# A change to a kernel

A Trainium2 kernel in Tile for eight cores. Each change is traced through the code before it is run; then its result is given, and at the end why.

## The inputs

From the reference program:

~~~python
D_MODEL = 1024
BATCH = 1
SEQ = 1024
DEPTH = 1
CONV_WIDTH = D_MODEL // 2
RWKV_WIDTH = D_MODEL - CONV_WIDTH
RWKV_HEAD = 64
RWKV_HEADS = RWKV_WIDTH // RWKV_HEAD
CONV_K = 31
DECAY_LORA = 64
A_LORA = 64
GATE_LORA = 160
D_FF = 2816
FFN_CONV_K = 3
N_RWKV_IN = 3 * RWKV_WIDTH + DECAY_LORA + A_LORA + GATE_LORA
N_IN = 2 * CONV_WIDTH + N_RWKV_IN
RWKV_SPLITS = (RWKV_WIDTH, 2 * RWKV_WIDTH, 3 * RWKV_WIDTH,
               3 * RWKV_WIDTH + DECAY_LORA, 3 * RWKV_WIDTH + DECAY_LORA + A_LORA)
RMS_EPS = 1e-6
LN_EPS = 1e-5
LNX_EPS = 64e-5
kernel_name = 'hymba_conformer_rwkv7_convffn_adaln'
~~~

The reference program's inputs, by name, type and shape, before any split over the cores:

~~~text
x: bfloat16 [1, 1024, 1024]
c: bfloat16 [1, 1024]
ada_w: bfloat16 [1, 1024, 6144]
ada_b: bfloat16 [1, 6144]
mix_pre_g: bfloat16 [1, 1024]
mix_post_g: bfloat16 [1, 1024]
w_in: bfloat16 [1, 1024, 2848]
conv_dw_w: bfloat16 [1, 31, 512]
conv_dw_b: bfloat16 [1, 512]
conv_ln_g: bfloat16 [1, 512]
conv_ln_b: bfloat16 [1, 512]
rwkv_mu: bfloat16 [1, 1824]
w0: bfloat16 [1, 512]
w2: bfloat16 [1, 64, 512]
a0: bfloat16 [1, 512]
a2: bfloat16 [1, 64, 512]
g2: bfloat16 [1, 160, 512]
k_k: bfloat16 [1, 512]
k_a: bfloat16 [1, 512]
r_k: bfloat16 [1, 8, 64]
lnx_g: bfloat16 [1, 512]
lnx_b: bfloat16 [1, 512]
w_out: bfloat16 [1, 1024, 1024]
ffn_pre_g: bfloat16 [1, 1024]
ffn_post_g: bfloat16 [1, 1024]
w_up: bfloat16 [1, 1024, 5632]
ffn_dw_w: bfloat16 [1, 3, 5632]
ffn_dw_b: bfloat16 [1, 5632]
w_down: bfloat16 [1, 2816, 1024]
~~~

## The kernel

This version passes the check below. Parts that the changes do not touch are left out, as marked.

~~~python
import numpy as np
import ml_dtypes
import concourse.tile as tile
import concourse.bass as bass
from concourse import mybir
from concourse.libnrt import PhysicalAddress
from concourse.replica_groups import get_dma_mask_from_physical, logical_to_physical_core_id
BF = mybir.dt.bfloat16
F32 = mybir.dt.float32
AF = mybir.ActivationFunctionType
OP = mybir.AluOpType
A8 = ("core_a", "core_b", "hbm")
GROUP = [list(range(8))]
NT = 22
HALF = 11
LOG2 = 0.6931471805599453
def input_shard_spec():
    return {"ada_w": (None, A8, None), "c": (None, A8)}
def _consts():
    p = np.arange(128)
    s = p % 64
    t = np.arange(64)
    ident = np.eye(128)
    bones = (p[:, None] // 64 == p[None, :] // 64).astype(np.float64)
# ... lines 25 to 33 left out
    ones = np.ones((128, 128))
    return np.concatenate([ident, bones, g1, g2, md, mo, ist, ones], axis=1).astype(ml_dtypes.bfloat16)
def kernel(tc, ins, outs):
    nc = tc.nc
    out = outs[0]
    V, S, G, T = nc.vector, nc.scalar, nc.gpsimd, nc.tensor
    NOSYNC = mybir.DependencyInfo(mybir.DependencyClass.NoSync, mybir.DependencyReason.DATA)
    after = {}
    class Ordered:
        def __init__(self, eng, key):
            self.eng, self.key = eng, key
        def __getattr__(self, name):
            f = getattr(self.eng, name)
            def call(*a, **kw):
                r = f(*a, **kw)
                if self.key in after:
                    tc.add_manual_dep(r.ins, after[self.key].ins.name, NOSYNC, reason="order")
                return r
            return call
    V, T, S = Ordered(V, "V"), Ordered(T, "T"), Ordered(S, "S")
    SYNC = mybir.DependencyInfo(mybir.DependencyClass.Sync, mybir.DependencyReason.DATA)
    const_np = _consts()
    const_d = nc.inline_tensor(const_np, name="kconst")
    flag_d = nc.inline_tensor(np.tile(np.array([[0, 1, 1, 1, 1, 1, 1, 1]], np.float32), (128, 1)), name="kflag")
    S.preload_act_table_set("natural_log_exp_and_others")
    big = tc.sbuf_pool(name="big", bufs=1)
    psp = tc.psum_pool(name="psp", bufs=1)
    big_p = big.__enter__()
    ps_p = psp.__enter__()
    PSB = {"A": 2, "Y": 2, "U": 1, "B": 3}
    def PS(shape=(128, 512), dt=F32, tag="A"):
        return ps_p.tile(list(shape), dt, tag=tag, bufs=PSB[tag], name="ps_" + tag)
    def mm(o, l, r, start=True, stop=True, **kw):
        return T.matmul(o, lhsT=l, rhs=r, start=start, stop=stop, **kw)
    def bc(ap, n):
        return ap.unsqueeze(2).broadcast_to([ap.shape[0], ap.shape[1], n])
    cst = big_p.tile([128, const_np.shape[1]], BF, name="cst")
    ident = cst[:, 0:128]
    bones = cst[:, 128:256]
# ... lines 73 to 77 left out
    ones = cst[:, 704:832]
    colA = big_p.tile([128, 128], F32, name="colA")
    colE = big_p.tile([128, 64], F32, name="colE")
    colC = big_p.tile([128, 136], F32, name="colC")
    colD = big_p.tile([128, 64], F32, name="colD")
    xT = big_p.tile([128, 8, 128], BF, name="xT")
    modR = big_p.tile([128, 32], F32, name="modR")
    wout = big_p.tile([128, 8, 1024], BF, tag="wout", name="wout")
    uyT = big_p.tile([128, 8, 128], BF, name="uyT")
    win = big_p.tile([128, 8, 2848], BF, tag="regA", name="win")
    ada_r = big_p.tile([128, 8, 2, 512], BF, tag="regB", name="ada_r")
    diag = big_p.tile([128, 4, 31, 128], BF, tag="regC", name="diag")
# ... lines 90 to 93 left out
    def t1k(shape=(128, 512), dt=BF):
        cnt[0] += 1
        return w.tile(list(shape), dt, tag="t1k", bufs=7, name=f"t1k_{cnt[0]}")
    def t2k(shape=(128, 512), dt=F32):
        cnt[0] += 1
        return w.tile(list(shape), dt, tag="t2k", bufs=6, name=f"t2k_{cnt[0]}")
# ... lines 100 to 102 left out
    ccol = w.tile([128, 1], BF, name="ccol")
# ... lines 104 to 110 left out
    flagt = w.tile([128, 8], F32, name="flagt")
    nc.scalar.dma_start(out=flagt[:], in_=flag_d[:, :])
    rA = w.tile([128, 128], BF, name="rA")
    rE = w.tile([64, 128], BF, name="rE")
    rB = w.tile([128, 128], BF, name="rB")
    rC = w.tile([128, 128], BF, name="rC")
    rD = w.tile([64, 128], BF, name="rD")
# ... lines 118 to 120 left out
    def rows(ap):
        return ap.rearrange("(r c) -> r c", c=128)
    small = []
    rowpos = {}
    def load_rows(t, tl, pos, name, n, src):
        rowpos[name] = (t, pos)
        small.append((tl[pos:pos + n, :], src))
        return pos + n
# ... lines 129 to 133 left out
    w2a2 = w.tile([128, 512], BF, name="w2a2")
    w0a0 = w.tile([1, 2, 512], BF, name="w0a0")
# ... lines 136 to 147 left out
    g2a = w.tile([128, 512], BF, name="g2a")
    g2b = w.tile([32, 512], BF, name="g2b")
# ... lines 150 to 155 left out
    small.append((rD[48:56, :], rows(ins["ffn_post_g"][0])))
    def cA(name, i=0):
        return cAr(name, 1, i)
    def cAr(name, n, i=0):
        t, q = rowpos[name]
        return (colA if t == "A" else colE)[:, q + i:q + i + n]
    def do_small(n):
        for _ in range(n):
            if small:
                o, i = small.pop(0)
                nc.sync.dma_start(out=o, in_=i)
    wv = ins["w_in"][0].rearrange("(k p) n -> p k n", p=128)
    bulk = []
    def crit():
        return tc.high_priority(offset=4000)
    def bulk_dma(o, i, depth=3):
        d = nc.sync.dma_start(out=o, in_=i)
        if len(bulk) >= depth:
            tc.add_manual_dep(d.ins, bulk[-depth].ins.name, SYNC, reason="pace")
        if bulk:
            tc.add_manual_dep(d.ins, bulk[-1].ins.name, NOSYNC, reason="order")
        bulk.append(d)
        return d
    RW = 1024
# ... lines 180 to 195 left out
    def load_up(t0, n, tag, hold=None, a0=0, a1=99, tl=None):
        if tl is None:
            tl = big_p.tile([128, 8, 2, n * 128], BF, tag=tag, name=f"wup{t0}")
        for a in range(a0, min(a1, n), 2):
            b = min(a + 2, n)
            for gv in range(2):
                base = gv * 2816 + t0 * 128
                d = bulk_dma(tl[:, :, gv, a * 128:b * 128], wuv[:, :, base + a * 128:base + b * 128])
                if hold is not None and a == a0:
                    tc.add_manual_dep(d.ins, hold.ins.name, SYNC, reason="hold")
        for i in range(n):
            wup[t0 + i] = (tl, i)
        return tl
    ev1 = w.tile([128, 8, 16], F32, name="ev1")
    ev2 = w.tile([128, 8, 32], F32, name="ev2")
    mnR = w.tile([128, 8, 128], BF, name="mnR")
    stR = w.tile([128, 8, 64], BF, name="stR")
    cctx = tc.collective(replica_groups=GROUP, shared_outs=[ev1[:], ev2[:], mnR[:], stR[:]], sems=4)
    cc = cctx.__enter__()
    epsc = w.tile([128, 4], F32, name="epsc")
# ... lines 216 to 219 left out
    mhalf = w.tile([128, 1], F32, name="mhalf")
    V.memset(mhalf[:], -0.5)
    eps6 = big_p.tile([128, 1], F32, name="eps6")
    V.memset(eps6[:], 1e-6)
    def sigmoid_steps(dst, src, tmp, post_bias=None):
        S.activation(tmp, src, AF.Exp, scale=-1.0)
        S.activation(tmp, tmp, AF.Ln, bias=1.0)
        if post_bias is None:
            return S.activation(dst, tmp, AF.Exp, scale=-1.0)
        return S.activation(dst, tmp, AF.Exp, scale=-1.0, bias=post_bias)
    cf = w.tile([128, 4], F32, name="cf")
    V.tensor_scalar(cf[:, 0:1], ccol[:], -40.0, None, OP.max)
    sigmoid_steps(cf[:, 1:2], cf[:, 0:1], cf[:, 2:3])
    csb = w.tile([128, 1], BF, name="csb")
# ... lines 234 to 237 left out
    mine1 = w.tile([128, 16], F32, name="mine1")
    V.tensor_copy(mine1[:], pm[:])
    cc.remote_dma_broadcast_einops(ev1[:], mine1[:], remote_sem=cc.sems[0], repeat="R p f -> S p R f")
    cc.wait_inc(cc.sems[0], 16, acquire=[ev1[:]])
    def cols(dst, src, n, on_act=False):
        pt = PS((128, 128), BF)
        T.transpose(pt[:, 0:n], src[0:n, :], ident[0:n, 0:n])
        if on_act:
            S.activation(dst[:, 0:n], pt[:, 0:n], AF.Copy)
        else:
            V.tensor_copy(dst[:, 0:n], pt[:, 0:n])
    def keep_warm(src, n):
        pw_ = PS()
        for _ in range(n):
            mm(pw_[:], ones, src)
# ... lines 253 to 255 left out
    ss = w.tile([128, 4], F32, name="ss")
    rst = w.tile([128, 4], F32, name="rst")
    flag = w.tile([128, 1], F32, name="flag")
# ... lines 259 to 277 left out
    colB = w.tile([128, 128], BF, name="colB")
    cols(colB, rB, 124, True)
    keep_warm(xn[:, 0:512], 3)
    modM = w.tile([128, 16], F32, name="modM")
    s1 = w.tile([128, 8], F32, name="s1")
    shf = w.tile([128, 8], F32, name="shf")
    hT = w.tile([128, 8, 160], BF, name="hT")
    hh = t1k((128, 8, 32))
    with crit():
        V.tensor_reduce(modM[:], ev1[:].rearrange("p r f -> p f r"), mybir.AxisListType.X, OP.add)
        V.tensor_tensor(modM[:], modM[:], cAr("ada_b", 16), OP.add)
        V.scalar_tensor_tensor(s1[:], modM[:, 8:16], 1.0, cAr("mix_pre_g", 8), OP.add, OP.mult)
        for k in range(8):
            if k % 2:
                S.activation(hT[:, k, 32:160], ptn[k % 2][:, k // 2, :], AF.Identity, scale=s1[:, k:k + 1], bias=modM[:, k:k + 1])
            else:
                V.tensor_scalar(hT[:, k, 32:160], ptn[k % 2][:, k // 2, :], s1[:, k:k + 1], modM[:, k:k + 1], OP.mult, OP.add)
        V.tensor_scalar(shf[:], modM[:, 0:8], flag[:], None, OP.mult)
        V.tensor_tensor(hh[:], pth[:], bc(s1[:], 32), OP.mult)
        V.tensor_tensor(hT[:, :, 0:32], hh[:], bc(shf[:], 32), OP.add)
    omu = w.tile([128, 15], F32, name="omu")
    V.tensor_scalar(omu[:], cAr("mu", 15), -1.0, 1.0, OP.mult, OP.add)
    def mkdiag(j):
        for a, b in ((0, 16), (16, 31)):
            G.tensor_tensor(diag[:, j, a:b, :], ident.unsqueeze(1).broadcast_to([128, b - a, 128]),
                            bc(colB[:, 0:124].rearrange("p (k j) -> p k j", j=4)[:, a:b, j], 128), OP.mult)
    for j in range(3):
        mkdiag(j)
    def proj(po, c0, m):
        for k in range(8):
            mm(po, win[:, k, c0:c0 + m], hT[:, k, :], start=(k == 0), stop=(k == 7))
    def shift(dst, po, mi, m=128):
        tmp = w.tile([128, 128], F32, tag="sht", bufs=3, name="sht")
        S.activation(tmp[0:m, :], po[0:m, 32:160], AF.Identity, scale=omu[0:m, mi:mi + 1])
        V.scalar_tensor_tensor(dst, po[0:m, 31:159], cA("mu", mi)[0:m, :], tmp[0:m, :], OP.mult, OP.add)
    rs = w.tile([128, 4, 128], BF, name="rs")
    ks = w.tile([128, 4, 128], BF, name="ks")
    vs = w.tile([128, 4, 128], BF, name="vs")
    def rkv_p(c0, h2, tag="A"):
        pp = PS((128, 2, 160), tag=tag)
        for i in range(2):
            proj(pp[:, i, :], c0 + (h2 * 2 + i) * 128, 128)
        return pp
    def rkv_s(pp, dst, m0, h2):
        for i in range(2):
            j = h2 * 2 + i
            shift(dst[:, j, :], pp[:, i, :], m0 + j)
    def rkv(dst, c0, m0, h2, tag="A"):
        rkv_s(rkv_p(c0, h2, tag), dst, m0, h2)
    uT = w.tile([128, 4, 160], BF, name="uT")
    pconv = PS((128, 4, 128), tag="Y")
    def u_proj_p(j, tag="A"):
        pu = PS((128, 2, 160), tag=tag)
        proj(pu[:, 0, :], j * 128, 128)
        proj(pu[:, 1, :], 512 + j * 128, 128)
        return pu
    def u_proj_s(j, pu):
        ug = w.tile([128, 160], F32, tag="ugt", bufs=3, name="ug")
        V.tensor_scalar(ug[:], pu[:, 1, :], -40.0, None, OP.max)
        us = w.tile([128, 160], F32, tag="ugt", bufs=3, name="us")
        sigmoid_steps(us[:], ug[:], ug[:])
        V.tensor_tensor(uT[:, j, :], pu[:, 0, :], us[:], OP.mult)
    uc = w.tile([128, 4, 128], BF, name="uc")
    def conv(j, q):
        for kk in range(8 * q, min(8 * q + 8, 31)):
            mm(pconv[:, j, :], diag[:, j, kk, :], uT[:, j, 2 + kk:2 + kk + 128], start=(kk == 0), stop=(kk == 30))
        if q == 3:
            S.activation(uc[:, j, :], pconv[:, j, :], AF.Identity, bias=cA("conv_dw_b", j))
    pl = PS((128, 3, 160))
    lor = t1k((128, 128), F32)
    lorb = t1k((128, 128))
    tn = t1k((128, 128), F32)
    tn2 = t1k((128, 128), F32)
    zw = t2k((128, 4, 128))
    za = t2k((128, 4, 128))
    cum = t2k((128, 512))
    cum8 = cum[:].rearrange("p (a b) -> p a b", b=64)
    scm = w.tile([128, 512], BF, name="scm")
    V.memset(scm[:], 1.0)
    V.memset(scm[:].rearrange("p (a b) -> p a b", b=64)[:, :, 0:1], 0.0)
    Eex = w.tile([128, 8, 65], BF, name="Eex")
    V.memset(Eex[:, :, 0:1], 1.0)
    Einv = w.tile([128, 4, 128], BF, name="Einv")
    Pend = w.tile([128, 8], F32, name="Pend")
    kx = t1k((128, 4, 128))
    sqk = t1k((128, 4, 128))
    inv = t2k((128, 512))
    invb = t1k((128, 4, 128))
    at = w.tile([128, 4, 128], BF, tag="at", bufs=1, name="at")
    kkn = t1k((128, 4, 128))
    bb = t1k((128, 4, 128))
    gd0 = w.tile([128, 128], F32, name="gd0")
    gd1 = w.tile([128, 128], F32, name="gd1")
    QR = [w.tile([128, 8, 64], BF, name=f"QR{q}") for q in range(2)]
    Bc = w.tile([128, 8, 64], BF, name="Bc")
    km = w.tile([128, 4, 128], BF, tag="km", bufs=1, name="km")
    k2 = w.tile([128, 4, 128], BF, name="k2")
    Kc = w.tile([128, 8, 64], BF, name="Kc")
    Bh = w.tile([128, 8, 64], BF, name="Bh")
    Kh = w.tile([128, 8, 64], BF, name="Kh")
    vc = w.tile([128, 4, 128], BF, tag="vc", bufs=1, name="vc")
    DiagP = w.tile([128, 8, 64], BF, name="DiagP")
    def v8(t):
        return t[:].rearrange("p a (c i) -> p (a c) i", c=2)
    with crit():
        proj(pl[:, 0, :], RW + 1536, 128)
        proj(pl[:, 1, :], RW + 1664, 128)
        proj(pl[0:32, 2, :], RW + 1792, 32)
        shift(lor[:], pl[:, 0, :], 12)
        V.tensor_scalar(tn[0:64, :], lor[0:64, :], 2.0, -40.0, OP.mult, OP.max)
        sigmoid_steps(tn2[0:64, :], tn[0:64, :], tn[0:64, :])
        V.tensor_scalar(lorb[0:64, :], tn2[0:64, :], 2.0, -1.0, OP.mult, OP.add)
        V.tensor_copy(lorb[64:128, :], lor[64:128, :])
# ... lines 391 to 396 left out
        for j in range(4):
            mm(pw[:, j, :], w0a0[0:1, 0, j * 128:(j + 1) * 128], ones[0:1, :], start=True, stop=False)
            mm(pw[:, j, :], w2a2[0:64, j * 128:(j + 1) * 128], lorb[0:64, :], start=False, stop=True)
        V.tensor_scalar(zw[:], pw[:], -40.0, None, OP.max)
        sigmoid_steps(zw[:], zw[:], zw[:], post_bias=mhalf[:])
        pa = PS((128, 4, 128))
        for j in range(4):
            mm(pa[:, j, :], w0a0[0:1, 1, j * 128:(j + 1) * 128], ones[0:1, :], start=True, stop=False)
            mm(pa[:, j, :], w2a2[64:128, j * 128:(j + 1) * 128], lorb[64:128, :], start=False, stop=True)
        V.tensor_scalar(za[:], pa[:], -40.0, None, OP.max)
        V.tensor_tensor_scan(cum[:], scm[:], zw[:].rearrange("p a b -> p (a b)"), 0.0, OP.mult, OP.add)
        for j in range(4):
            V.tensor_scalar(kx[:, j, :], ks[:, j, :], cA("k_k", j), None, OP.mult)
        V.tensor_tensor(sqk[:], kx[:], kx[:], OP.mult)
        S.activation(za[:], za[:], AF.Exp, scale=-1.0)
        S.activation(za[:], za[:], AF.Ln, bias=1.0)
        S.activation(at[:], za[:], AF.Exp, scale=-1.0)
        S.activation(Eex[:, :, 1:65], cum8, AF.Exp, scale=-1.0)
        S.activation(Einv[:].rearrange("p a b -> p (a b)"), cum[:], AF.Exp)
    with crit():
        psq = PS(tag="B")
        mm(psq[:], bones, sqk[:].rearrange("p a b -> p (a b)"))
        V.tensor_scalar(inv[:], psq[:], 1e-24, 2.0 ** 32, OP.max, OP.mult)
        S.activation(inv[:], inv[:], AF.Ln)
        inv_done = S.activation(invb[:].rearrange("p a b -> p (a b)"), inv[:], AF.Exp, scale=-0.5, bias=epsc[:, 3:4])
        V.tensor_tensor(kkn[:], kx[:], invb[:], OP.mult)
        V.tensor_tensor(bb[:], at[:], kkn[:], OP.mult)
        V.tensor_tensor(QR[0][:], v8(kkn), Eex[:, :, 0:64], OP.mult)
        Bc_done = V.tensor_tensor(Bc[:], v8(bb), v8(Einv), OP.mult)
    after["S"] = inv_done
    pvs = [rkv_p(RW + 1024, h2, "Y") for h2 in range(2)]
    pus = [u_proj_p(j) for j in range(2)]
    after["V"] = Bc_done
    oka = w.tile([128, 4], F32, name="oka")
    with crit():
        V.tensor_scalar(oka[:], cAr("k_a", 4), -1.0, 1.0, OP.mult, OP.add)
    S.activation(Pend[:].unsqueeze(2), cum8[:, :, 63:64], AF.Exp, scale=-1.0)
    with crit():
        G.tensor_tensor(Bh[:], Bc[:], bc(Pend[:], 64), OP.mult)
        G.tensor_tensor(DiagP[:], ist.unsqueeze(1).broadcast_to([128, 8, 64]), bc(Pend[:], 64), OP.mult)
    HC = [(h, c) for h in range(8) for c in range(2)]
    def ro(h):
        return slice(64 * (h % 2), 64 * (h % 2) + 64)
    def co(c):
        return slice(64 * c, 64 * c + 64)
    def mb(m, n=4):
        return m.unsqueeze(1).broadcast_to([128, n, m.shape[1]])
    def tile2(name, shape=(128, 4, 64), tag=None):
        return [w.tile(list(shape), BF, tag=f"{tag or name}_{e}", bufs=1, name=f"{name}_{e}") for e in range(2)]
    def half(tag="A", dt=F32):
        return PS((128, 4, 64), dt, tag=tag)
    Dm, Om, DT = tile2("Dm"), tile2("Om"), tile2("DT")
    RB, KQ, RK = tile2("RB"), tile2("KQ"), tile2("RK")
    P0T = tile2("P0T")
    pAs = []
    with crit():
        for e in range(2):
            pA = PS((128, 2, 4, 64), tag="B")
            for j in range(4):
                for c in range(2):
                    mm(pA[co(c), 0, j, :], Bc[ro(e), 2 * j + c, :], QR[0][ro(e), 2 * j + c, :])
                    pA_mm = mm(pA[co(c), 1, j, :], QR[0][ro(e), 2 * j + c, :], Bc[ro(e), 2 * j + c, :])
            V.tensor_tensor(DT[e][:], pA[:, 0, :, :], mb(mG1[:, 0:64]), OP.mult)
            V.tensor_tensor(Dm[e][:], pA[:, 1, :, :], mb(mD), OP.mult)
            V.tensor_tensor(P0T[e][:], DT[e][:], mb(ist), OP.add)
            pAs.append(pA)
        for e in range(2):
            V.tensor_tensor(Om[e][:], pAs[e][:, 1, :, :], mb(mO), OP.mult)
        for h2 in range(2):
            rkv_s(pvs[h2], vs, 8, h2)
    def f_m0():
        pm2 = PS((128, 32), tag="U")
        for j in range(32):
            mm(pm2[:, j:j + 1], ada[:, 2048 + j * 128:2048 + (j + 1) * 128], csb[:])
        mine2 = w.tile([128, 32], F32, name="mine2")
        V.tensor_copy(mine2[:], pm2[:])
        cc.remote_dma_broadcast_einops(ev2[:], mine2[:], remote_sem=cc.sems[3], repeat="R p f -> S p R f")
        cc.wait_inc(cc.sems[3], 16, acquire=[ev2[:]])
    after["T"] = pA_mm
    f_m0()
    load_up(0, 4, "regB")
# ... lines 478 to 483 left out
    rkv(rs, RW, 0, 1)
    after.clear()
    regA = load_up(4, 11, "regA", a1=4)
    RHS = w.tile([128, 8, 128], BF, tag="m2k", bufs=3, name="RHS")
    Vt = w.tile([128, 8, 64], BF, name="Vt")
    Bn = w.tile([128, 8, 64], BF, name="Bn")
    Kn = w.tile([128, 8, 64], BF, name="Kn")
    def tok_major(dst, src_of, scale=None, eng="s"):
        pt = PS((128, 4, 128), BF, tag="U")
        for j in range(4):
            T.transpose(pt[:, j, :], src_of(j), ident)
        i = pt[:].rearrange("p j (e k) -> p (j e) k", e=2)
        if scale is not None:
            S.activation(dst, i, AF.Copy, scale=scale)
        elif eng == "s":
            S.activation(dst, i, AF.Copy)
        else:
            V.tensor_copy(dst, i)
    def masked(dst, src, q, mk):
        for e in range(2):
            pg = half()
            for j in range(4):
                for c in range(2):
                    mm(pg[co(c), j, :], src[ro(e), 2 * j + c, :], QR[q][ro(e), 2 * j + c, :])
            S.activation(dst[e][:], pg[:], AF.Copy)
            G.tensor_tensor(dst[e][:], dst[e][:], mb(mk), OP.mult)
    def f_k2():
        for j in range(4):
            S.activation(km[:, j, :], at[:, j, :], AF.Identity, scale=cA("k_a", j), bias=oka[:, j:j + 1])
    def f_k3():
        V.tensor_tensor(k2[:], km[:], ks[:], OP.mult)
        V.tensor_tensor(Kc[:], v8(k2), v8(Einv), OP.mult)
        G.tensor_tensor(Kh[:], Kc[:], bc(Pend[:], 64), OP.mult)
    def f_v():
        pvm = PS(tag="U")
        mm(pvm[:], bones, vs[:].rearrange("p a b -> p (a b)"))
        V.scalar_tensor_tensor(vc[:].rearrange("p a b -> p (a b)"), pvm[:], -1.0 / 64,
                               vs[:].rearrange("p a b -> p (a b)"), OP.mult, OP.add)
        tok_major(Vt[:], lambda j: vc[:, j, :])
    def f_kq():
        for e in range(2):
            pg = half("U")
            for j in range(4):
                for c in range(2):
                    mm(pg[co(c), j, :], Kc[ro(e), 2 * j + c, :], QR[0][ro(e), 2 * j + c, :])
            V.tensor_tensor(KQ[e][:], pg[:], mb(mG2[:, 0:64]), OP.mult)
    def f_q():
        tok_major(RHS[:, :, 0:64], lambda j: QR[0][:, 2 * j:2 * j + 2, :].rearrange("p a b -> p (a b)"))
    def f_r():
        V.tensor_tensor(QR[1][:], v8(rs), Eex[:, :, 1:65], OP.mult)
        masked(RB, Bc, 1, mG1[:, 64:128])
    def f_rk():
        masked(RK, Kc, 1, mG2[:, 64:128])
    def f_bn():
        tok_major(Bn[:], lambda j: Bh[:, 2 * j:2 * j + 2, :].rearrange("p a b -> p (a b)"), scale=-1.0)
        tok_major(Kn[:], lambda j: Kh[:, 2 * j:2 * j + 2, :].rearrange("p a b -> p (a b)"))
    def f_kv():
        pkv = PS((128, 8, 64), tag="U")
        for h, c in HC:
            mm(pkv[co(c), h, :], KQ[h % 2][co(c), h // 2, :], Vt[co(c), h, :])
        S.activation(RHS[:, :, 64:128], pkv[:], AF.Copy)
    gs0 = t1k((128, 128))
    gs1 = t1k((128, 128))
    gg = w.tile([128, 4, 128], BF, name="gg")
    rk = w.tile([128, 4, 128], BF, tag="km", bufs=1, name="rk")
    brk = w.tile([128, 4, 128], BF, name="brk")
    A1 = w.tile([128, 4, 128], BF, tag="at", bufs=1, name="A1")
    A2 = w.tile([128, 4, 128], BF, tag="vc", bufs=1, name="A2")
    def f_g1():
        V.tensor_scalar(gd0[:], gd0[:], -40.0, None, OP.max)
        sigmoid_steps(gs0[:], gd0[:], gd0[:])
        V.tensor_scalar(gd1[0:32, :], gd1[0:32, :], -40.0, None, OP.max)
        sigmoid_steps(gs1[0:32, :], gd1[0:32, :], gd1[0:32, :])
    def f_g2():
        pgt = PS((128, 4, 128))
        for j in range(4):
            mm(pgt[:, j, :], g2a[:, j * 128:(j + 1) * 128], gs0[:], start=True, stop=False)
            mm(pgt[:, j, :], g2b[:, j * 128:(j + 1) * 128], gs1[0:32, :], start=False, stop=True)
        S.activation(gg[:], pgt[:], AF.Copy)
    def f_b1():
        V.tensor_tensor(rk[:], rs[:], k2[:], OP.mult)
        for j in range(4):
            V.tensor_scalar(brk[:, j, :], bones, cA("r_k", j), None, OP.mult)
    def f_b2():
        pb = PS((128, 4, 128))
        for j in range(4):
            mm(pb[:, j, :], brk[:, j, :], rk[:, j, :])
        V.tensor_tensor(A2[:], pb[:], vs[:], OP.mult)
    def f_b3():
        for j in range(4):
            V.scalar_tensor_tensor(A2[:, j, :], A2[:, j, :], cA("lnx_b", j), gg[:, j, :], OP.add, OP.mult)
    def f_b4():
        for j in range(4):
            S.activation(A1[:, j, :], gg[:, j, :], AF.Copy, scale=cA("lnx_g", j))
    mub = t1k((128, 128), F32)
    ud = w.tile([128, 4, 128], BF, name="ud")
    usq = t1k((128, 4, 128))
    ur = t1k((128, 128), F32)
    ul = t2k((128, 4, 128))
    ulc = t2k((128, 4, 128))
    def f_c1():
        pmu = PS((128, 128))
        for j in range(4):
            mm(pmu[:], ones, uc[:, j, :], start=(j == 0), stop=(j == 3))
        S.activation(mub[:], pmu[:], AF.Copy, scale=1.0 / 512)
    def f_c2():
        V.tensor_tensor(ud[:], uc[:], mub[:].unsqueeze(1).broadcast_to([128, 4, 128]), OP.subtract)
    def f_c3():
        V.tensor_tensor(usq[:], ud[:], ud[:], OP.mult)
        pvr = PS((128, 128))
        for j in range(4):
            mm(pvr[:], ones, usq[:, j, :], start=(j == 0), stop=(j == 3))
        S.activation(ur[:], pvr[:], AF.Ln, scale=1.0 / 512, bias=epsc[:, 1:2])
        S.activation(ur[:], ur[:], AF.Exp, scale=-0.5)
    def f_c4():
        V.tensor_tensor(ul[:], ud[:], ur[:].unsqueeze(1).broadcast_to([128, 4, 128]), OP.mult)
    def f_c5():
        for j in range(4):
            S.activation(ul[:, j, :], ul[:, j, :], AF.Identity, scale=cA("conv_ln_g", j), bias=cA("conv_ln_b", j))
    def f_c6():
        V.tensor_scalar(ulc[:], ul[:], -40.0, None, OP.max)
        sigmoid_steps(ulc[:], ulc[:], ulc[:])
    def f_c7():
        V.tensor_tensor(uyT[:, 0:4, :], ul[:], ulc[:], OP.mult)
    gtg = big_p.tile([128, 8], F32, name="gtg")
    s2 = big_p.tile([128, 8], F32, name="s2")
    gfc = big_p.tile([128, 8], F32, name="gfc")
    shB = big_p.tile([128, 8, 128], BF, name="shB")
    gfr = big_p.tile([128, 1024], BF, name="gfr")
    dgs = t2k((128, 8, 128), BF)
    def f_m1():
        cols(colC, rC, 128)
        ptD = PS((128, 64), BF)
        T.transpose(ptD[:, 0:64], rD[0:64, :], ident[0:64, 0:64])
        V.tensor_copy(colD[:], ptD[:])
        V.tensor_copy(colC[:, 128:132], colD[:, 0:4])
    def f_m2():
        V.tensor_reduce(modR[:], ev2[:].rearrange("p r f -> p f r"), mybir.AxisListType.X, OP.add)
        V.tensor_tensor(modR[:], modR[:], cAr("ada_b", 32, 16), OP.add)
        V.tensor_tensor(gtg[:], modR[:, 0:8], cAr("mix_post_g", 8), OP.mult)
        V.scalar_tensor_tensor(s2[:], modR[:, 16:24], 1.0, cAr("ffn_pre_g", 8), OP.add, OP.mult)
        V.tensor_tensor(gfc[:], modR[:, 24:32], colD[:, 48:56], OP.mult)
        G.tensor_copy(shB[:], bc(modR[:, 8:16], 128))
        G.tensor_tensor(dgs[:], mb(ident, 8), bc(gfc[:], 128), OP.mult)
    def f_m3():
        for q in range(2):
            pgf = PS()
            for k in range(4):
                mm(pgf[:, k * 128:(k + 1) * 128], ones, dgs[:, 4 * q + k, :])
            S.activation(gfr[:, q * 512:(q + 1) * 512], pgf[:], AF.Copy)
    def f_x():
        ptx = PS((128, 8, 128), BF)
        for k in range(8):
            T.transpose(ptx[:, k, :], xo[:, k * 128:(k + 1) * 128], ident)
        S.activation(xT[:], ptx[:], AF.Copy)
    urgent = [f_k2, f_k3, f_q, f_v, f_kq, f_kv, f_bn]
    convs = [lambda j=j, q=q: conv(j, q) for j in range(4) for q in range(4)]
    fillers = [f_g1] + convs[0:4] + [f_r, f_rk, f_b1] + convs[4:8]
    post = [convs[8:9], convs[9:10], convs[10:11], convs[11:12] + [f_g2], convs[12:13], convs[13:14] + [f_b4]]
    def f_y(c):
        pR = half("B")
        for h in range(8):
            mm(pR[ro(h), h // 2, :], XQ(h)[co(c)], RB[h % 2][co(c), h // 2, :])
        for h in range(8):
            mm(pYc[c][ro(h), h // 2, :], Vt[co(c), h, :], RK[h % 2][co(c), h // 2, :], start=(h < 2), stop=False)
            loc = mm(pYc[c][ro(h), h // 2, :], XV(h)[co(c)], RB[h % 2][co(c), h // 2, :], start=False, stop=False)
        rh = V.tensor_tensor(RhT[c][:], pR[:], chk(QR[1][:], c), OP.add)
        tc.add_manual_dep(rh.ins, loc.ins.name, SYNC, reason="row tiles")
    def fill(n=1):
        for _ in range(n):
            if fillers:
                fillers.pop(0)()
    def step(lhs, rhs, fins, nfill=1):
        with crit():
            step_(lhs, rhs, fins)
            if urgent:
                urgent.pop(0)()
        fill(nfill)
    def step_(lhs, rhs, fins):
        for e in range(2):
            po = half("B")
            STEP[0] += 1
            for j in range(4):
                for c in range(2):
                    mm(po[co(c), j, :], lhs[e][co(c), j, :], rhs[e][co(c), j, :])
            for f in fins:
                f(e, po)
    STEP = [0]
    def s_copy(dst):
        return lambda e, po: S.activation(dst[e][:], po[:], AF.Copy)
    def v_copy(dst):
        return lambda e, po: V.tensor_copy(dst[e][:], po[:])
    def v_add(dst, prev):
        return lambda e, po: V.tensor_tensor(dst[e][:], po[:], prev(e), OP.add)
# ... lines 678 to 685 left out
    Em, ET, F0T = tile2("Em"), tile2("ET"), late2("F0T", "Dm")
    step(Om, P2T, [v_add(F0T, lambda e: mb(ist)), s_copy(ET)])
    step(P2T, Om, [s_copy(Em)])
    E2, E2T, F1T, E4, F2T = (late2(*a) for a in (("E2", "D2"), ("E2T", "D2T"), ("F1T", "P1T"), ("E4", "D4"), ("F2T", "P0T")))
# ... lines 690 to 694 left out
    X = tile2("X", (128, 4, 128))
    def prod2(lhs, rhs, dst):
        with crit():
            prod2_(lhs, rhs, dst)
    def prod2_(lhs, rhs, dst):
        for e in range(2):
            po = PS((128, 4, 128), tag="B")
            for j in range(4):
                for c in range(2):
                    mm(po[co(c), j, :], lhs[e][co(c), j, :], rhs(e, j)[co(c)])
            if e == 0:
                S.activation(dst[e][:], po[:], AF.Copy)
            else:
                V.tensor_copy(dst[e][:], po[:])
    prod2(P2T, lambda e, j: RHS[:, 2 * j + e, :], X0)
    step(E4, F1T, [v_add(F2T, pv(F1T))])
    prod2(F2T, lambda e, j: X0[e][:, j, :], X)
    XQ = lambda h: X[h % 2][:, h // 2, 0:64]
    XV = lambda h: X[h % 2][:, h // 2, 64:128]
    def chk(t, c):
        return t.rearrange("p (j c) k -> p j c k", c=2)[:, :, c, :]
    def mmd(o, l, r, **kw):
        for q in range(2):
            last = mm(o[64 * q:64 * q + 64], l, r, **kw)
        return last
    Mm, Nm = late2("Mm", "Em"), late2("Nm", "ET")
    MTd = w.tile([128, 4, 64], BF, name="MTd")
    with crit():
        pMT = half("B")
        for h in range(8):
            mm(pMT[ro(h), h // 2, :], Bn[co(0), h, :], XQ(h)[co(0)])
        V.tensor_tensor(MTd[:], pMT[:], chk(DiagP[:], 0), OP.add)
        for c in (1, 0):
            pMN = PS((128, 2, 4, 64), tag="B")
            for h in range(8):
                mm(pMN[ro(h), 0, h // 2, :], XQ(h)[co(c)], Bn[co(c), h, :])
            for h in range(8):
                mm(pMN[ro(h), 1, h // 2, :], Kn[co(c), h, :], Vt[co(c), h, :], start=True, stop=False)
                mm(pMN[ro(h), 1, h // 2, :], Bn[co(c), h, :], XV(h)[co(c)], start=False, stop=True)
            V.tensor_tensor(Mm[c][:], pMN[:, 0, :, :], chk(DiagP[:], c), OP.add)
            S.activation(Nm[c][:], pMN[:, 1, :, :], AF.Copy)
    mnS = w.tile([128, 8, 128], BF, tag="m2k", bufs=3, name="mnS")
    def par(t, e):
        return t.rearrange("p (j e) k -> p j e k", e=2)[:, :, e, :]
    with crit():
        for e in range(2):
            pc = PS((128, 4, 128), tag="B")
            for j in range(4):
                mmd(pc[:, j, 0:64], MTd[ro(e), j, :], Mm[1][ro(e), j, :])
                mmd(pc[:, j, 64:128], Mm[1][ro(e), j, :], Nm[0][ro(e), j, :], start=True, stop=False)
                mmd(pc[:, j, 64:128], ist[ro(e), :], Nm[1][ro(e), j, :], start=False, stop=True)
            if e == 0:
                S.activation(par(mnS[:], e), pc[:], AF.Copy)
            else:
                mn_done = V.tensor_copy(par(mnS[:], e), pc[:])
    cc.remote_dma_broadcast_einops(mnR[:], mnS[:], remote_sem=cc.sems[1], rearrange="R p S f -> S p R f")
    cc.wait_inc(cc.sems[1], 16, acquire=[mnR[:]])
    fill(99)
    RhT = late2("RhT", "DT")
    stS = w.tile([128, 8, 64], BF, name="stS")
    G.memset(stS[:, 0, :], 0.0)
    with crit():
        after["V"] = V.tensor_copy(stS[:, 1, :], mnR[:, 0, 64:128])
    for r in range(1, 7):
        with crit():
            pst = PS((128, 64), tag="B")
            after["T"] = mmd(pst[:], mnR[0:64, r, 0:64], stS[0:64, r, :])
            after["V"] = V.tensor_tensor(stS[:, r + 1, :], pst[:], mnR[:, r, 64:128], OP.add)
        for f in post[r - 1]:
            f()
    cc.remote_dma_broadcast_einops(stR[:], stS[:], remote_sem=cc.sems[2], rearrange="R p S f -> S p R f")
    cc.wait_inc(cc.sems[2], 16, acquire=[stR[:]])
    cctx.__exit__(None, None, None)
    del after["V"]
    for f in convs[14:16]:
        f()
    pYc = [PS((128, 4, 64), tag="Y") for _ in range(2)]
    f_y(0)
    f_y(1)
    for f in (f_c1, f_b2, f_m1, f_c2, f_c3, f_c4, f_x, f_b3, f_c5, f_m2, f_c6, f_c7):
        f()
    pO = [PS((128, 4, 128), tag="B") for _ in range(2)]
    def wout_u(i):
        for k in range(4):
            mm(pO[i // 4][:, i % 4, :], wout[:, k, i * 128:(i + 1) * 128], uyT[:, k, :], start=False, stop=(k == 3 and i % 4 == 3))
    with crit():
        pS1 = half()
        S1T = t1k((128, 4, 64))
        for h in range(8):
            mm(pS1[ro(h), h // 2, :], Mm[0][ro(h), h // 2, :], stR[ro(h), h, :])
        st_in = V.tensor_tensor(S1T[:], pS1[:], Nm[0][:], OP.add)
        for c in range(2):
            for h in range(8):
                st = stR[ro(h), h, :] if c == 0 else S1T[ro(h), h // 2, :]
                mm(pYc[c][ro(h), h // 2, :], st, RhT[c][ro(h), h // 2, :], start=False, stop=(h >= 6))
        pyv = []
        for c in range(2):
            ysq = t1k((128, 4, 64))
            S.activation(ysq[:], pYc[c][:], AF.Square)
            pyv.append(half())
            mm(pyv[c][:].rearrange("p a b -> p (a b)"), bones, ysq[:].rearrange("p a b -> p (a b)"))
        for c in range(2):
            cs = slice(64 * c, 64 * c + 64)
            yo = t1k((128, 4, 64))
            V.tensor_tensor(yo[:], pYc[c][:], A1[:, :, cs], OP.mult)
            yr = t1k((128, 4, 64), F32)
            S.activation(yr[:], pyv[c][:], AF.Ln, scale=1.0 / 64, bias=epsc[:, 2:3])
            yr2 = t1k((128, 4, 64))
            S.activation(yr2[:], yr[:], AF.Exp, scale=-0.5)
            yd = t1k((128, 4, 64))
            V.tensor_tensor(yd[:], yo[:], yr2[:], OP.mult)
            V.tensor_tensor(uyT[:, 4:8, cs], yd[:], A2[:, :, cs], OP.add)
            for i in range(8):
                for k in range(4, 8):
                    yo_mm = mm(pO[i // 4][:, i % 4, cs], wout[:, k, i * 128:(i + 1) * 128], uyT[:, k, cs], start=(k == 4 and i % 4 == 0 and c == 0), stop=False)
    after["T"] = yo_mm
    for i in range(8):
        wout_u(i)
    f_m3()
    after.clear()
    load_up(4, 11, "regA", st_in, 4, 99, regA)
    load_up(15, 7, "regC")
    p1.__exit__(None, None, None)
    p2 = tc.sbuf_pool(name="p2", bufs=1)
    w2p = p2.__enter__()
    wdn = w2p.tile([128, NT, 1024], BF, name="wdn")
    for q in range(0, NT, 2):
        bulk_dma(wdn[:, q:q + 2, :], wdv[:, q:q + 2, :])
    gat = big_p.tile([128, 8, 1024], BF, tag="wout", name="gat")
    zh = [w2p.tile([128, 9, 4 * n], BF, name=f"zh{n}") for n in (12, 10)]
    for z in zh:
        V.memset(z[:, 0, :], 0.0)
    cctx2 = tc.collective(replica_groups=GROUP, shared_outs=[zh[0][:], zh[1][:]], sems=2)
    cc2 = cctx2.__enter__()
    def tsum(dst, parts, eps):
        ps = PS((128, 128))
        for k in range(8):
            mm(ps[:], ones, parts(k), start=(k == 0), stop=(k == 7))
        tmp = w2p.tile([128, 128], F32, tag="rs", bufs=2, name="rs")
        S.activation(tmp[:], ps[:], AF.Ln, scale=1.0 / 1024, bias=eps)
        return S.activation(dst[:], tmp[:], AF.Exp, scale=-0.5)
    def over4(t):
        return t[:].unsqueeze(1).broadcast_to([128, 4, 128])
    msq = [w2p.tile([128, 4, 128], BF, tag=f"tb{q}", name=f"msq{q}") for q in range(2)]
    S.activation(msq[0][:], pO[0][:], AF.Square)
    S.activation(msq[1][:], pO[1][:], AF.Square)
    mr = w2p.tile([128, 128], BF, name="mr")
    mg = [w2p.tile([128, 4, 128], BF, name=f"mg{q}") for q in range(2)]
    for q in (1, 0):
        V.tensor_tensor(mg[q][:], pO[q][:], bc(gtg[:, 4 * q:4 * q + 4], 128), OP.mult)
    tsum(mr, lambda k: msq[k // 4][:, k % 4, :], eps6[:])
    keep_warm(msq[1][:].rearrange("p a b -> p (a b)"), 6)
    x2T = w2p.tile([128, 8, 128], BF, name="x2T")
    xsq = w2p.tile([128, 8, 128], BF, tag="ta0", name="xsq")
    for q in range(2):
        sl = slice(4 * q, 4 * q + 4)
        V.tensor_tensor(mg[q][:], mg[q][:], over4(mr), OP.mult)
        V.tensor_tensor(x2T[:, sl, :], mg[q][:], xT[:, sl, :], OP.add)
        if q == 0:
            S.activation(xsq[:, sl, :], x2T[:, sl, :], AF.Square)
        else:
            V.tensor_tensor(xsq[:, sl, :], x2T[:, sl, :], x2T[:, sl, :], OP.mult)
    xrb = w2p.tile([128, 128], BF, name="xrb")
    xg = w2p.tile([128, 8, 128], BF, tag="ta1", name="xg")
# ... lines 859 to 863 left out
    tc.add_manual_dep(pre.ins, rs_exp.ins.name, NOSYNC, reason="order")
    x2 = w2p.tile([128, 1024], BF, name="x2")
    def final_rows():
        ptx2 = PS((128, 8, 128), BF)
        for k in range(8):
            T.transpose(ptx2[:, k, :], x2T[:, k, :], ident)
        S.activation(x2[:], ptx2[:].rearrange("p a b -> p (a b)"), AF.Copy)
    final_rows()
    h2T = w2p.tile([128, 8, 128], BF, name="h2T")
    for q in range(2):
        sl = slice(4 * q, 4 * q + 4)
        V.tensor_tensor(xg[:, sl, :], xg[:, sl, :], over4(xrb), OP.mult)
        V.tensor_tensor(h2T[:, sl, :], xg[:, sl, :], shB[:, sl, :], OP.add)
    for r in range(8):
        G.memset(gat[:, r, :], 0.0)
    act = w2p.tile([128, NT, 128], BF, name="act")
    cva = w2p.tile([128, 2, NT, 128], BF, name="cva")
    zl = [w2p.tile([128, 2, n, 2], BF, name=f"zl{n}") for n in (12, 10)]
    def fw_col(tap, tl):
        q = tap * 44 + tl
        return colC[:, q:q + 1]
    def fb_col(tl):
        return colD[:, 4 + tl:5 + tl]
    pD = [PS(tag="B") for _ in range(2)]
    def down(k, qs=(0, 1)):
        for q in qs:
            mm(pD[q][:], act[:, k, :], wdn[:, k, q * 512:(q + 1) * 512], start=(k == 0), stop=(k == NT - 1))
    def halo(hf, t0, n):
        with crit():
            cc2.remote_dma_broadcast_einops(zh[hf][:, 1:9, :], zl[hf][:].rearrange("p a b c -> p (a b c)"),
                                            remote_sem=cc2.sems[hf], repeat="R p f -> S p R f")
        cc2.wait_inc(cc2.sems[hf], 16, acquire=[zh[hf][:]])
        zp = w2p.tile([128, 2, n, 2], F32, name=f"zp{hf}")
        V.tensor_copy(zp[:].rearrange("p a b c -> p (a b c)"), zh[hf][:, bass.ds(pid_v, 1), :].rearrange("p a b -> p (a b)"))
        pr = w2p.tile([128, 2, n, 2], F32, name=f"pr{hf}")
        V.tensor_copy(pr[:], cva[:, :, t0:t0 + n, 0:2])
        cw = colC[:, 0:132].rearrange("p (t g m) -> p t g m", t=3, g=2)[:, :, :, t0:t0 + n]
        for zi, tap, tok in ((0, 0, 0), (1, 1, 0), (1, 0, 1)):
            tmpa = w2p.tile([128, 2, n], F32, name=f"tmpa{hf}{zi}{tok}")
            V.tensor_tensor(tmpa[:], zp[:, :, :, zi], cw[:, tap, :, :], OP.mult)
            added = V.tensor_tensor(pr[:, :, :, tok], pr[:, :, :, tok], tmpa[:], OP.add)
        sgh = w2p.tile([128, n, 2], F32, name=f"sgh{hf}")
# ... lines 906 to 909 left out
    for gi, (g0, g1) in enumerate(groups):
        n = g1 - g0
        hf, t0 = (0, 0) if gi < 3 else (1, 12)
        for gv in range(2):
            tag = "AYAYU"[(2 * gi + gv) % 5]
# ... lines 915 to 922 left out
            if gv == 0:
                for i in range(n):
                    S.activation(cv[:, i, :], pz[:, i, :], AF.Identity, scale=fw_col(2, g0 + i), bias=fb_col(g0 + i))
                V.tensor_copy(zlo, pz[:, 0:n, 126:128])
                for i in range(n):
# ... lines 928 to 930 left out
            else:
                zt = w2p.tile([128, 4, 128], BF, tag="zt", bufs=3, name="zt")
                S.activation(zt[:, 0:n, :], pz[:, 0:n, :], AF.Copy)
                V.tensor_copy(zlo, zt[:, 0:n, 126:128])
                c1 = w2p.tile([128, 4, 128], BF, tag="c1", bufs=2, name="c1")
                c0 = w2p.tile([128, 4, 128], BF, tag="c0", bufs=2, name="c0")
                G.tensor_tensor(c1[:, 0:n, :], zt[:, 0:n, :], bc(colC[:, 44 + NT + g0:44 + NT + g1], 128), OP.mult)
                G.tensor_tensor(c0[:, 0:n, :], zt[:, 0:n, :], bc(colC[:, NT + g0:NT + g1], 128), OP.mult)
                for i in range(n):
                    t = NT + g0 + i
                    if i == 3:
                        V.tensor_scalar(cv[:, i, :], zt[:, i, :], fw_col(2, t), fb_col(t), OP.mult, OP.add)
                    else:
                        S.activation(cv[:, i, :], pz[:, i, :], AF.Identity, scale=fw_col(2, t), bias=fb_col(t))
                V.tensor_tensor(cv[:, :, 1:128], cv[:, :, 1:128], c1[:, 0:n, 0:127], OP.add)
                V.tensor_tensor(cv[:, :, 2:128], cv[:, :, 2:128], c0[:, 0:n, 0:126], OP.add)
        sg = w2p.tile([128, 4, 128], BF, tag="sg", bufs=2, name="sg")
        S.activation(sg[:, 0:n, :], cva[:, 0, g0:g1, :], AF.Silu)
        V.tensor_tensor(act[:, g0:g1, :], sg[:, 0:n, :], cva[:, 1, g0:g1, :], OP.mult)
        if gi == 2:
            silu0, fix0, after["V"] = halo(0, 0, 12)
        if gi == 3:
            after["V"], after["S"] = fix0, silu0
        if gi >= 4:
            for k in range(6 * gi - 24, 6 * gi - 18):
                down(k)
    after.clear()
    last_silu = halo(1, 12, 10)[0]
    cctx2.__exit__(None, None, None)
# ... lines 960 to 962 left out
    tc.add_manual_dep(pre.ins, last_silu.ins.name, NOSYNC, reason="order")
# ... lines 964 to 966 left out
    fs = w2p.tile([128, 4], F32, name="fs")
    fj = w2p.tile([128, 512], BF, tag="tb0", name="fj")
    pg = [w2p.tile([128, 512], F32, tag=f"ta{q}", name=f"pg{q}") for q in range(2)]
    for q in range(2):
        S.activation(fj[:], pD[q][:], AF.Square, accum_out=fs[:, q:q + 1])
        if q == 0:
            S.activation(fs[:, 2:3], fs[:, 0:1], AF.Identity, scale=1.0 / 1024, bias=eps6[:])
    for q in range(2):
        V.tensor_tensor(pg[q][:], pD[q][:], gfr[:, q * 512:(q + 1) * 512], OP.mult)
    S.activation(fs[:, 3:4], fs[:, 1:2], AF.Ln, scale=1.0 / 1024, bias=fs[:, 2:3])
    fr = w2p.tile([128, 1], F32, name="fr")
    S.activation(fr[:], fs[:, 3:4], AF.Exp, scale=-0.5)
    QS = [slice(q * 256, (q + 1) * 256) for q in range(4)]
    ov = out[0].rearrange("(r p) f -> p r f", p=128)
    for q in range(4):
        V.scalar_tensor_tensor(gat[:, 0, QS[q]], pg[q // 2][:, (q % 2) * 256:(q % 2) * 256 + 256], fr[:], x2[:, QS[q]], OP.mult, OP.add)
        if q % 2:
            sl = slice((q - 1) * 256, (q + 1) * 256)
            nc.sync.dma_start(out=ov[:, 0, sl], in_=gat[:, 0, sl])
    for arm in tc.SwitchCoreId([mybir.EngineType.Pool], n=128):
# ... lines 987 to 989 left out
        if rank == 0:
# ... lines 991 to 995 left out
            for q in range(4):
                cc3.wait_inc(cc3.sems[q], total, acquire=[gat[:, 1:8, QS[q]]])
        else:
            to = PhysicalAddress.from_phys(root)
            for q in range(4):
# ... lines 1001 to 1009 left out
~~~

## The check

Each version is built for the chip and then run in the instruction-level simulator with its race detector on. The run must end, and the outputs must be finite and agree with the reference within bounds. A version can fail by a data race, a semaphore race, a deadlock, NaN or inf, wrong values, a read of memory that it has not written, or a refusal by the build. The simulator fills memory that was never written with NaN and refuses most reads of bytes that still belong to an earlier tile. Tile gives a tile its slot at its first write; tiles of one tag take their slots in the order in which the code first writes them, while other ready work may be reordered; a deadlock over slots is found when the kernel is built.

## Change 1, to the kernel above

~~~diff
--- before.py
+++ after.py
@@ -590,21 +590,27 @@
         V.tensor_tensor(ud[:], uc[:], mub[:].unsqueeze(1).broadcast_to([128, 4, 128]), OP.subtract)
     def f_c3():
         V.tensor_tensor(usq[:], ud[:], ud[:], OP.mult)
-        pvr = PS((128, 128))
+        pvr = PS((128, 128), tag="U")
         for j in range(4):
             mm(pvr[:], ones, usq[:, j, :], start=(j == 0), stop=(j == 3))
         S.activation(ur[:], pvr[:], AF.Ln, scale=1.0 / 512, bias=epsc[:, 1:2])
-        S.activation(ur[:], ur[:], AF.Exp, scale=-0.5)
+        after["S"] = S.activation(ur[:], ur[:], AF.Exp, scale=-0.5)
     def f_c4():
         V.tensor_tensor(ul[:], ud[:], ur[:].unsqueeze(1).broadcast_to([128, 4, 128]), OP.mult)
     def f_c5():
         for j in range(4):
-            S.activation(ul[:, j, :], ul[:, j, :], AF.Identity, scale=cA("conv_ln_g", j), bias=cA("conv_ln_b", j))
+            if j % 2:
+                V.tensor_scalar(ul[:, j, :], ul[:, j, :], cA("conv_ln_g", j), cA("conv_ln_b", j), OP.mult, OP.add)
+            else:
+                S.activation(ul[:, j, :], ul[:, j, :], AF.Identity, scale=cA("conv_ln_g", j), bias=cA("conv_ln_b", j))
+            if j % 2:
+                V.tensor_scalar(ulc[:, j - 1:j + 1, :], ul[:, j - 1:j + 1, :], -40.0, None, OP.max)
     def f_c6():
-        V.tensor_scalar(ulc[:], ul[:], -40.0, None, OP.max)
-        sigmoid_steps(ulc[:], ulc[:], ulc[:])
+        for h in (slice(0, 2), slice(2, 4)):
+            sigmoid_steps(ulc[:, h, :], ulc[:, h, :], ulc[:, h, :])
     def f_c7():
-        V.tensor_tensor(uyT[:, 0:4, :], ul[:], ulc[:], OP.mult)
+        for h in (slice(0, 2), slice(2, 4)):
+            V.tensor_tensor(uyT[:, h, :], ul[:, h, :], ulc[:, h, :], OP.mult)
     gtg = big_p.tile([128, 8], F32, name="gtg")
     s2 = big_p.tile([128, 8], F32, name="s2")
     gfc = big_p.tile([128, 8], F32, name="gfc")
@@ -623,8 +629,8 @@
         V.tensor_tensor(gtg[:], modR[:, 0:8], cAr("mix_post_g", 8), OP.mult)
         V.scalar_tensor_tensor(s2[:], modR[:, 16:24], 1.0, cAr("ffn_pre_g", 8), OP.add, OP.mult)
         V.tensor_tensor(gfc[:], modR[:, 24:32], colD[:, 48:56], OP.mult)
+        G.tensor_tensor(dgs[:], mb(ident, 8), bc(gfc[:], 128), OP.mult)
         G.tensor_copy(shB[:], bc(modR[:, 8:16], 128))
-        G.tensor_tensor(dgs[:], mb(ident, 8), bc(gfc[:], 128), OP.mult)
     def f_m3():
         for q in range(2):
             pgf = PS()
@@ -765,19 +771,19 @@
     cc.remote_dma_broadcast_einops(stR[:], stS[:], remote_sem=cc.sems[2], rearrange="R p S f -> S p R f")
     cc.wait_inc(cc.sems[2], 16, acquire=[stR[:]])
     cctx.__exit__(None, None, None)
-    del after["V"]
-    for f in convs[14:16]:
+    for f in (f_m1, f_b2, convs[14], convs[15], f_m2, f_x, f_b3):
         f()
     pYc = [PS((128, 4, 64), tag="Y") for _ in range(2)]
     f_y(0)
     f_y(1)
-    for f in (f_c1, f_b2, f_m1, f_c2, f_c3, f_c4, f_x, f_b3, f_c5, f_m2, f_c6, f_c7):
-        f()
+    with crit():
+        f_c1()
     pO = [PS((128, 4, 128), tag="B") for _ in range(2)]
     def wout_u(i):
         for k in range(4):
             mm(pO[i // 4][:, i % 4, :], wout[:, k, i * 128:(i + 1) * 128], uyT[:, k, :], start=False, stop=(k == 3 and i % 4 == 3))
-    with crit():
+    pyv, yos, yrs = [], [], []
+    def y_state():
         pS1 = half()
         S1T = t1k((128, 4, 64))
         for h in range(8):
@@ -786,31 +792,50 @@
         for c in range(2):
             for h in range(8):
                 st = stR[ro(h), h, :] if c == 0 else S1T[ro(h), h // 2, :]
-                mm(pYc[c][ro(h), h // 2, :], st, RhT[c][ro(h), h // 2, :], start=False, stop=(h >= 6))
-        pyv = []
+                after["T"] = mm(pYc[c][ro(h), h // 2, :], st, RhT[c][ro(h), h // 2, :], start=False, stop=(h >= 6))
         for c in range(2):
             ysq = t1k((128, 4, 64))
-            S.activation(ysq[:], pYc[c][:], AF.Square)
+            after["S"] = S.activation(ysq[:], pYc[c][:], AF.Square)
             pyv.append(half())
-            mm(pyv[c][:].rearrange("p a b -> p (a b)"), bones, ysq[:].rearrange("p a b -> p (a b)"))
+            after["T"] = mm(pyv[c][:].rearrange("p a b -> p (a b)"), bones, ysq[:].rearrange("p a b -> p (a b)"))
+            yos.append(t1k((128, 4, 64)))
+            V.tensor_tensor(yos[c][:], pYc[c][:], A1[:, :, 64 * c:64 * c + 64], OP.mult)
+        return st_in
+    def y_rms():
+        for c in range(2):
+            yr = t1k((128, 4, 64), F32)
+            S.activation(yr[:], pyv[c][:], AF.Ln, scale=1.0 / 64, bias=epsc[:, 2:3])
+            yrs.append(t1k((128, 4, 64)))
+            after["S"] = S.activation(yrs[c][:], yr[:], AF.Exp, scale=-0.5)
+    def y_out():
         for c in range(2):
             cs = slice(64 * c, 64 * c + 64)
-            yo = t1k((128, 4, 64))
-            V.tensor_tensor(yo[:], pYc[c][:], A1[:, :, cs], OP.mult)
-            yr = t1k((128, 4, 64), F32)
-            S.activation(yr[:], pyv[c][:], AF.Ln, scale=1.0 / 64, bias=epsc[:, 2:3])
-            yr2 = t1k((128, 4, 64))
-            S.activation(yr2[:], yr[:], AF.Exp, scale=-0.5)
             yd = t1k((128, 4, 64))
-            V.tensor_tensor(yd[:], yo[:], yr2[:], OP.mult)
+            V.tensor_tensor(yd[:], yos[c][:], yrs[c][:], OP.mult)
             V.tensor_tensor(uyT[:, 4:8, cs], yd[:], A2[:, :, cs], OP.add)
             for i in range(8):
                 for k in range(4, 8):
-                    yo_mm = mm(pO[i // 4][:, i % 4, cs], wout[:, k, i * 128:(i + 1) * 128], uyT[:, k, cs], start=(k == 4 and i % 4 == 0 and c == 0), stop=False)
+                    last = mm(pO[i // 4][:, i % 4, cs], wout[:, k, i * 128:(i + 1) * 128], uyT[:, k, cs], start=(k == 4 and i % 4 == 0 and c == 0), stop=False)
+        return last
+    def warm(n):
+        pkw = PS(tag="U")
+        for _ in range(n):
+            mm(pkw[:], ones, cst[:, 0:512])
+    with crit():
+        f_c2()
+        st_in = y_state()
+        f_c3()
+        y_rms()
+        f_c4()
+        yo_mm = y_out()
+        f_c5()
+        f_c6()
+        f_c7()
+    del after["S"]
+    f_m3()
     after["T"] = yo_mm
     for i in range(8):
         wout_u(i)
-    f_m3()
     after.clear()
     load_up(4, 11, "regA", st_in, 4, 99, regA)
     load_up(15, 7, "regC")
~~~

### Trace

1. Hunks in order.
 - f_c3: `pvr` moves from PSUM tag A to tag U, and its Exp becomes `after["S"]`.
 - f_c5: odd j goes to VectorE, and the clamp into `ulc` moves here in two pairs.
 - f_c6 and f_c7: each splits into halves `slice(0, 2)` and `slice(2, 4)`.
 - f_m2: the two GpSimd lines swap.
 - After cctx: `del after["V"]` goes. f_m1, f_b2, convs 14 and 15, f_m2, f_x and f_b3 now run before f_y. f_c1 runs after f_y, in `crit()`.
 - The state block becomes `y_state`, `y_rms` and `y_out`, with lists `pyv, yos, yrs` (tags A and t1k), interleaved with f_c2 to f_c7.
 - `warm` is defined. f_m3 moves ahead of `after["T"] = yo_mm` and wout_u.

2. PSUM tag U has one slot. Its earlier users, such as `pkv`, are evacuated by ScalarE or VectorE in blocks already issued (`fill(99)` precedes the state loop; urgent items go inside the steps). `pvr` is [128,128] fp32, 512 bytes, inside one bank. It is read by the Ln that follows, after which the slot is free. `warm` would take U too, but it is never called. The next printed use is the FFN's "AYAYU". No two U tiles need to be live together.

3. PSUM tag A has two slots. First writes in order: `pt` and `ptD` (f_m1), `pb` (f_b2), `ptx` (f_x), `pmu`, `pS1`, `pyv[0]`, `pyv[1]`, then two `pgf`. `ptx` is 8*128 bf16, 2048 bytes, one bank. `pmu` ends with the `mub` copy. `pS1` ends with `st_in = V.tensor_tensor(S1T[:], pS1[:], Nm[0][:], OP.add)`, which the c=1 state matmuls need anyway.
 After that, both slots belong to `pyv` until y_rms. Does anything between ask for A? Between them stands only f_c3, whose old default tag was A. Had it stayed there, f_c3 would have waited on y_rms's `yr` reads, which are ordered behind f_c3's Exp. With `tag="U"` that cycle does not exist. f_m3's `pgf` come after y_rms, so they find free slots.

4. Tags B and Y. `pYc` takes both Y slots at the first f_y writes. `pconv` must be finished by then, and its last reader is the Identity in `conv(3, 3)`, which is convs[15], placed before f_y. B: `pR` twice, each freed by `RhT`, then two `pO` first written in y_out; three slots suffice.

5. t1k has seven slots. gs0 and gs1 end in f_g2 (post[3]). Printed first writes from there: mub, S1T, ysq0, yos0, ysq1, yos1, usq, ur, yr0, yrs0, yr1, yrs1, yd0, yd1.
 Live sets in program order:
 - at ysq1: yos0, ysq1, and possibly S1T and ysq0 still draining: four;
 - at ur: yos0, yos1, ur: three;
 - at yrs1: yos0, yos1, ur, yrs0, yr1, yrs1: six;
 - at yd0: ur is dead after f_c4, leaving yos0, yos1, yrs0, yrs1, yd0: five.
 Would a strict rotation hurt? It would give yr1 the slot of yos0, which is still needed by y_out. Slots come from the pool of free ones, however, so yr1 takes a freed slot such as usq's. Each wait is for an earlier tile whose readers do not depend on the waiter. No cycle follows.

6. t2k has six slots. `dgs` is now first written before `ul` and `ulc`. The three coexist until f_c7 and f_m3; cum and inv had their last printed readers at Pend and invb. `dgs` is 8*128*2 = 2048 bytes, as are ul and ulc. Three live tiles fit.

7. Order edges. The question is whether any `after` entry points forward. `after["V"]` stays at the r=6 add, before every later V call. `after["T"]` advances from the last `mmd` to the state matmuls, then each pyv matmul, then `yo_mm`. `after["S"]` advances from ysq to ur's Exp to yrs's Exp. Each is read only by calls traced later on the same engine, so all edges run backward. `del after["S"]` has a key, set several times. `after.clear()` later drops V and T.

8. Moved reads.
 - f_b2 needs rk and brk from f_b1 (fillers, drained by `fill(99)`).
 - f_b3 needs gg from f_g2 (post[3]) and A2 from f_b2, listed earlier.
 - f_m2 reads `colD[:, 48:56]`, written in f_m1, first in the list, and ev2, acquired by `cc.wait_inc(cc.sems[3], 16, acquire=[ev2[:]])` in f_m0.
 - f_x's xo is produced in left-out lines; its use only moves within the same region.
 - y_state's A1 comes from f_b4 in post[5].
 - f_m3's dgs comes from f_m2.
 All writers precede their readers under the same names. The GpSimd swap touches different outputs.

9. f_c5 in trips. j=0: ScalarE writes ul[:,0]. j=1: VectorE writes ul[:,1], then `ulc[:, 0:2]` is clamped from ul[:,0:2], both written. j=3: `ulc[:, 2:4]` likewise. The pointer scalars are columns of colA or colE, both F32, so they meet the Trainium skill's VectorE rule that two [P, 1] scalars share a dtype. f_c6 applies Exp, Ln, Exp in place to 0:2 and 2:4; f_c7 multiplies both halves, writing all of uyT[:, 0:4]. The formula is unchanged.

10. `pYc` accumulation. f_y's matmuls use row tile co(c) against column tile ro(h); the state matmuls use rows ro(h). Could these row tiles meet in one bank and quadrant, which the Trainium skill's PSUM page calls a collision? The state matmul reads `RhT[c]`, and `tc.add_manual_dep(rh.ins, loc.ins.name, SYNC, reason="row tiles")` makes RhT wait for completion of the last f_y matmul of that c. The new crit placement cannot bypass that data dependency. ysq (ScalarE) and yos (VectorE) both read pYc[c]; Tile serializes two engines on one bank.

11. `pO` accumulation. In y_out the start flag is at k=4, i%4==0, c=0, so i=0 and i=4 each clear one bank. The other columns then overwrite first and add after; c=1 writes the other 64 columns. wout_u has start=False, and `after["T"] = yo_mm` keeps it behind `last`, the c=1, i=7, k=7 matmul. Since the Trainium skill states that matmuls start and complete in program order, the clear cannot land after those sums. f_m3 now precedes this point, but it writes A banks, not pO.

12. Remaining names. y_state returns `st_in`, used by `load_up(4, 11, "regA", st_in, ...)`; y_out returns `last`. `yos`, `yrs` and `pyv` are filled for c=0 and c=1 before indexing. load_up(15) into regC reuses diag's space, whose readers end at convs[15].

13. Weighing: the riskiest new access is the long hold of both A banks by pyv across f_c3. It is closed by `pvr = PS((128, 128), tag="U")`; six of seven t1k slots is the next tightest place. No definite fault is found, so the forecast is that the version passes. The residual risk is slot choice in t1k and unseen allocations.

Verdict before the run: it passes the check (chance of passing: 85 in 100).

### Result

The version passed the check.

## Why change 1 passed

A near version deadlocked:

~~~text
concourse.bass_interp.DeadlockException: Deadlock detected!
Tile gat_1852 (needed by I-1940, InstMemset from kernel.py::903) is waiting for a slot of tag 'wout' of pool 'big' (bufs=1); all of that tag's slots are held by wout_108.
Tile ps_A_1675 (needed by I-1676, InstMatmult from kernel.py::48) is waiting for a slot of tag 'A' of pool 'psp' (bufs=2); all of that tag's slots are held by ps_A_1664, ps_A_1670.
If the tiles on a line above must be live at the same time, raise bufs= for their tag or give some of them another tag.
Core 0, ins I-1677, InstMatmult from kernel.py::48 deadlocked waiting for instruction I-1676, InstMatmult from kernel.py::48 to start in instruction I-1677
[cut]
~~~

From that version to this one:

~~~diff
--- before.py
+++ after.py
@@ -591,5 +591,5 @@
     def f_c3():
         V.tensor_tensor(usq[:], ud[:], ud[:], OP.mult)
-        pvr = PS((128, 128))
+        pvr = PS((128, 128), tag="U")
         for j in range(4):
             mm(pvr[:], ones, usq[:, j, :], start=(j == 0), stop=(j == 3))
~~~

The tightest place is PSUM tag A, which has two slots (`PSB = {"A": 2, ...}`). In `y_state` both are taken by `pyv[0]` and `pyv[1]`, and they are read only by the Ln in `y_rms`. Between the two calls stands `f_c3()`, which needs one PSUM tile, `pvr`. The line `pvr = PS((128, 128), tag="U")` takes it from another bank.

The near version has `pvr = PS((128, 128))`, tag A by default. Its message says ps_A_1675, needed by matmul I-1676, waits while both A slots are held by ps_A_1664 and ps_A_1670; the one line that differs puts `pvr` on tag A, so these are `pvr` and the two `pyv` tiles, the only A tiles still live there. The cycle closes through ScalarE order. f_c3 ends with `after["S"] = S.activation(ur[:], ur[:], AF.Exp, scale=-0.5)`, and the first Ln of `y_rms` gets an edge to it, the second by way of the Exp between them, so the Ln reads that would free `pyv` wait for ur's Exp, which waits for the `pvr` matmuls, which wait for a slot.

The line on `gat` and tag 'wout' is likely a consequence: `gat` reuses the slot of `wout`, whose last readers come after the stuck matmul. The rule, a tile waits until a slot of its tag is free, comes from the message.

On a chip. No chip run of this version is shown, and a pass in the simulator leaves that open.

The trace in hindsight. The forecast was right. Step 3 decided it: it named the cycle that the near version's message shows, and the line that removes it. Step 2 stands: `warm` is never called, so the next printed use of tag U is in the FFN. Step 5's peak of six t1k tiles at yrs1 recounts (yos0, yos1, ur, yrs0, yr1, yrs1): yr0 is rightly absent, since its last reader is the Exp that writes yrs0. Step 5 assumed slots come from a free pool, and step 8 rested on left-out lines for `xo`; the pass settles the slot doubt for this build.

To carry over. When blocks are interleaved so that PSUM tiles stay live across another block, count the tag's slots against that block's tiles, and follow the manual order edges to see whether the reads that free the slots wait on it.
